# A change to a kernel

A Trainium2 kernel in raw Bass. Each change is traced through the code before it is run; then its result is given, and at the end why.

## The inputs

From the reference program:

~~~python
D_MODEL = 2048
BATCH = 1
SEQ = 256
DEPTH = 2
N_MIXERS = 2
HEAD_DIM = 64
N_HEADS = D_MODEL // HEAD_DIM
SWA_KV_HEADS = 8
SWA_GROUP = N_HEADS // SWA_KV_HEADS
WINDOW = 128
BLOCK = 128
ROPE_THETA = 500000.0
ROT_DIM = HEAD_DIM // 4
D_FF = int(math.ceil((8 * D_MODEL / 3) / 256) * 256)
N_SWA = (DEPTH + 1) // 2
N_FOX = DEPTH // 2
RMS_EPS = 1e-6
kernel_name = "hybrid_swa_sink_fox_swiglu_sandwich"
_drawn_inputs = setup_inputs
def setup_inputs(seed: int = 0) -> dict:
    key = jax.random.key(seed)
    ks = jax.random.split(key, 10)
    f32 = jnp.float32
    x = jax.random.normal(ks[0], (BATCH, SEQ, D_MODEL), f32)
    positions = jnp.broadcast_to(jnp.arange(SEQ, dtype=jnp.int32), (BATCH, SEQ)).astype(jnp.int32)
    norm_gains = 1.0 + 0.05 * jax.random.normal(ks[1], (DEPTH, 4, D_MODEL), f32)
    swa_in_dim = (N_HEADS + 2 * SWA_KV_HEADS) * HEAD_DIM
    swa_w_in = jax.random.normal(ks[2], (N_SWA, D_MODEL, swa_in_dim), f32) * D_MODEL ** -0.5
    swa_sinks = 0.5 * jax.random.normal(ks[3], (N_SWA, N_HEADS), f32)
    swa_w_out = jax.random.normal(ks[4], (N_SWA, N_HEADS * HEAD_DIM, D_MODEL), f32) * (N_HEADS * HEAD_DIM) ** -0.5
    fox_in_dim = 3 * N_HEADS * HEAD_DIM + N_HEADS
    fox_w_in = jax.random.normal(ks[5], (N_FOX, D_MODEL, fox_in_dim), f32) * D_MODEL ** -0.5
    fox_b_f = 2.0 + 0.5 * jax.random.normal(ks[6], (N_FOX, N_HEADS), f32)
    fox_w_out = jax.random.normal(ks[7], (N_FOX, N_HEADS * HEAD_DIM, D_MODEL), f32) * (N_HEADS * HEAD_DIM) ** -0.5
    ffn_w_gate_up = jax.random.normal(ks[8], (DEPTH, D_MODEL, 2 * D_FF), f32) * D_MODEL ** -0.5
    ffn_w_down = jax.random.normal(ks[9], (DEPTH, D_FF, D_MODEL), f32) * D_FF ** -0.5
    return {"x": x, "positions": positions, "norm_gains": norm_gains,
            "swa_w_in": swa_w_in, "swa_sinks": swa_sinks, "swa_w_out": swa_w_out,
            "fox_w_in": fox_w_in, "fox_b_f": fox_b_f, "fox_w_out": fox_w_out,
            "ffn_w_gate_up": ffn_w_gate_up, "ffn_w_down": ffn_w_down}
def setup_inputs(seed=0):
    import zlib
    import numpy as np
    out = dict(_drawn_inputs(seed))
    spreads = {}
    factors = {}
    for name, (base, spread) in spreads.items():
        noise = np.random.default_rng([zlib.crc32(name.encode()), seed]).standard_normal(out[name].shape)
        drawn = base * np.exp(spread * noise) if base else spread * noise
        out[name] = __import__('jax').numpy.asarray(drawn.astype(out[name].dtype))
    for name, factor in factors.items():
        out[name] = (out[name] * factor).astype(out[name].dtype)
    return out
~~~

## The kernel

This version passes the check below. Parts that the changes do not touch are left out, as marked.

~~~python
from contextlib import ExitStack
import concourse.bass as bass
import numpy as np
from concourse import mybir
from concourse.alu_op_type import AluOpType as ALU
F32 = mybir.dt.float32
F32R = mybir.dt.float32r
I32 = mybir.dt.int32
ACT = mybir.ActivationFunctionType
AX = mybir.AxisListType
P = 128
D = 2048
SEQ = 256
NT = SEQ // P
KT = D // P
CH = 512
NC_D = D // CH
DH = 64
NH = D // DH
GH = CH // DH
NG = NH // GH
# ... lines 22 to 25 left out
HALF = ROT // 2
# ... lines 27 to 31 left out
UT = 16
STEPS = NT * UT
RING = 24
STAGE = 8
PAIR = 2
NSTAGE = STAGE // PAIR
LOOP_UNITS = 3
LT = LOOP_UNITS * UT
SWA_UNITS = 2 + NG
FOX_UNITS = 3 * NG
U_SWA = 0
U_SWA_OUT = U_SWA + SWA_UNITS
U_FFN = [U_SWA_OUT + NC_D, 0]
U_FOX = U_FFN[0] + 3 * FG
# ... lines 46 to 53 stand in the diff
X_STEPS = (8, 11, 14, 18)
X_REST_STEPS = (10, 13, 16, 20)
# ... lines 56 to 62 stand in the diff
    if not last:
        return s // UT, s % UT
    if s < 24:
        return s // 12, s % 12
    return (s - 24) // 4, 12 + s % 4
def transposes_in_order():
    number = {}
    def use(*key):
        number[key] = len(number)
# ... lines 72 to 93 stand in the diff
TR = transposes_in_order()
TR_LOOP = TR[("qk", U_FOX + 6, 0)] - TR[("qk", U_FOX + 3, 0)]
def build(nc, x, positions, norm_gains, swa_w_in, swa_sinks, swa_w_out,
          fox_w_in, fox_b_f, fox_w_out, ffn_w_gate_up, ffn_w_down, out):
    with ExitStack() as ctx:
        def sb(name, shape, dt=F32):
            return ctx.enter_context(nc.sbuf_tensor(name, shape, dt))
        def sem(name):
            return ctx.enter_context(nc.semaphore(name))
        ring_hi = sb("ring_hi", [P, RING, CH], F32R)
        ring_lo = sb("ring_lo", [P, RING, CH], F32R)
        stage = sb("stage", [P, STAGE, CH])
        x_sb = sb("x_sb", [P, NT, D])
        a_hi = sb("a_hi", [P, KT, SEQ], F32R)
        a_lo = sb("a_lo", [P, KT, SEQ], F32R)
        ident = sb("ident", [P, P])
        mask = sb("mask", [P, 3, P])
# ... lines 111 to 114 left out
        sinks_p = sb("sinks_p", [P, NH])
        b_f = sb("b_f", [P, NH])
        ones = sb("ones", [P, 1])
        inv_freq = sb("inv_freq", [P, HALF])
        half_pow = sb("half_pow", [P, 1])
        pos_i = sb("pos_i", [P, NT], I32)
        pos_f = sb("pos_f", [P, NT])
        ssq = sb("ssq", [P, NT, NC_D])
        xsq = sb("xsq", [P, NT])
        post_ms = sb("post_ms", [P, NT])
        post_r = sb("post_r", [P, NT])
        pre_ms = sb("pre_ms", [P, NT])
        pre_r = sb("pre_r", [P, NT])
        carrier = sb("carrier", [P, 1])
# ... lines 129 to 136 stand in the diff
        base = arena.manual_sbuf_range[0] if arena.manual_sbuf_range else nc.lookup_mloc(arena).addr
        base = (base + 127) // 4096 * 4096 + 3968 if base % 4096 > 3968 else base // 4096 * 4096 + 3968
        def at(name, offset, shape, dt=F32):
            return nc.alloc_sbuf_tensor_at(name, shape, dt, offset=base + offset)
        o_t = at("o_t", 0, [P, KT, SEQ])
        stg = at("stg", 16 * KB, [P, NT, CH])
# ... lines 143 to 151 stand in the diff
        h_hi = at("h_hi", 0, [P, 4, SEQ], F32R)
        h_lo = at("h_lo", 4 * KB, [P, 4, SEQ], F32R)
        h_sb = at("h_sb", 8 * KB, [P, NT, CH])
        fg_raw = at("fg_raw", 0, [P, KT, NH])
        fg_hi = at("fg_hi", 2 * KB, [P, KT, NH], F32R)
        fg_lo = at("fg_lo", 4 * KB, [P, KT, NH], F32R)
        tri = at("tri", 6 * KB, [P, P])
        fz = at("fz", 7 * KB, [P, 6, NT, NH])
        cum_t = at("cum_t", 9 * KB, [NH, SEQ])
        rope_tmp = at("rope_tmp", 41 * KB, [P, GH, ROT])
        gains_in = at("gains_in", 0, [P, P])
        trig = at("trig", 1 * KB, [P, 8, NT, HALF])
        bank = [ctx.enter_context(nc.psum_tensor(f"bank{b}", [P, CH], F32)) for b in range(8)]
        main = bank[0:4]
        o_ps, tr_ps = bank[2], bank[3]
        s_ps = bank[4:6]
        xt_ps = bank[6:8]
        x_ps = [bank[b] for b in (6, 7, 4, 5)]
        x_loaded = [sem(f"x_loaded{n}") for n in range(NT * NC_D)]
        gains_loaded, pos_loaded, sinks_loaded, bf_loaded, sinks_turned = (
            sem(n) for n in ("gains_loaded", "pos_loaded", "sinks_loaded", "bf_loaded", "sinks_turned"))
        consts_made, gains_tr, gains_made, trig_step, rope_made = (sem(n) for n in ("consts_made", "gains_tr", "gains_made", "trig_step", "rope_made"))
        ident_made, rope_part = sem("ident_made"), sem("rope_part")
        raw_loaded = [sem(f"raw_loaded{k}") for k in range(NSTAGE)]
        hi_ready, lo_ready, tile_used = sem("hi_ready"), sem("lo_ready"), sem("tile_used")
        proj_done, proj_read, roped = sem("proj_done"), sem("proj_read"), sem("roped")
# ... lines 178 to 185 stand in the diff
        ht_done, ht_hi, ht_lo = sem("ht_done"), sem("ht_hi"), sem("ht_lo")
        down_done, y_added, y_squared = sem("down_done"), sem("y_added"), sem("y_squared")
        gb_loaded, post_sum, post_mean, post_rstd = sem("gb_loaded"), sem("post_sum"), sem("post_mean"), sem("post_rstd")
        y_gained, x_new = sem("y_gained"), sem("x_new")
        x_sum = sem("x_sum")
        x_squared, pre_mean, pre_rstd = sem("x_squared"), sem("pre_mean"), sem("pre_rstd")
        xt_done, xt_hi, xt_lo = sem("xt_done"), sem("xt_hi"), sem("xt_lo")
        fg_loaded, fg_hi_made, fg_lo_made, fg_done = sem("fg_loaded"), sem("fg_hi_made"), sem("fg_lo_made"), sem("fg_done")
        zt_read, z_done = sem("zt_read"), sem("z_done")
        fz_dve, fz_act, tri_made, cum_done, cum_made, cum_stored = (sem(n) for n in ("fz_dve", "fz_act", "tri_made", "cum_done", "cum_made", "cum_stored"))
        cum_loaded = [sem(f"cum_loaded{k}") for k in range(4)]
        biased, stored = sem("biased"), sem("stored")
        cum_dram = nc.dram_tensor("cum_scratch", (NH, SEQ), F32, kind="Internal").ap()
        def weights(u, i, pr):
            def cols(w, first, row=0):
# ... lines 201 to 204 left out
            if u < U_FFN[0]:
                G, half = divmod(pr, 2)
# ... lines 207 to 209 left out
            if u < U_FOX or u >= U_FFN[1]:
                layer = 0 if u < U_FOX else 1
                g, part = divmod(u - U_FFN[layer], 3)
# ... lines 213 to 218 left out
            if u < U_FOX_OUT:
                c, part = divmod(u - U_FOX, 3)
                return cols(fox_w_in[0], c * CH + (D, 2 * D, 0)[part] + i * CH)
            return cols(fox_w_out[0], CH * (u - U_FOX_OUT))
        def loads_before(pair):
            turn = pair // NSTAGE + 1
# ... lines 225 to 241 left out
        def tok(t):
            return slice(t * P, (t + 1) * P)
# ... lines 244 to 260 left out
        def ffn_part(u):
            for layer in range(2):
                if U_FFN[layer] <= u < U_FFN[layer] + 3 * FG:
                    return (layer, *divmod(u - U_FFN[layer], 3))
            return None
        def attended(u):
            if 3 <= u <= 6:
                return u - 3
# ... lines 269 to 277 stand in the diff
            return u in (0, 2, 3, 4, 5) or (U_FOX <= u < U_FOX_OUT and (u - U_FOX) % 3 != 1)
        def qk_transposed(u, s):
            if u <= 1:
                return [(0, t) for t in range(NT) if (u, s) == (1, 14 + 6 * t)]
            found = []
            if holds_qk(u) and s == (28 if u == U_FOX else 24 if attended(u) is None else STD["qk0"]):
                found.append((u, 0))
            if holds_qk(u - 1) and s == (LAST if u == U_SWA_OUT or u == U_FOX_OUT else STD)["tr"]:
# ... lines 286 to 314 left out
        def _(sp):
            def load_x(t, q):
                sp.dma_start(x_sb[:, t, col(q)], x[0, tok(t), col(q)]).then_inc(x_loaded[2 * q + t], 16)
            def unit(u, i):
                for pr in range(UT // PAIR):
                    if u == 0:
                        load_x(pr % 2, pr // 2)
                    pair = u * (UT // PAIR) + pr
                    slot = pair % NSTAGE
                    if pair >= NSTAGE:
                        sp.wait_ge(raw_loaded[slot], 16)
                        sp.wait_ge(lo_ready, PAIR * (pair - NSTAGE + 1) + LT * i)
                    to = stage[:, slot * PAIR:(slot + 1) * PAIR, :]
                    if U_SWA_OUT <= u < U_FFN[0]:
                        for a, rows in enumerate(weights(u, i, pr)):
                            sp.dma_start(to[DH * a:DH * (a + 1)], rows).then_inc(raw_loaded[slot], 16)
# ... lines 331 to 333 left out
            for t in range(NT):
                for q in range(NC_D):
                    sp.wait_ge(x_new, 8 * 3 + 4 * t + q + 1)
                    sp.dma_start(out[0, tok(t), col(q)], x_sb[:, t, col(q)]).then_inc(stored, 16)
            sp.wait_ge(stored, 16 * NT * NC_D)
        @block.scalar
        def _(act):
            act.dma_start(gains_in[:, :], norm_gains.rearrange("l g (k p) -> (l g k) p", p=P)).then_inc(gains_loaded, 16)
            def round_tile(u, i, j):
                n = u * UT + j
                pair = n // PAIR
                if j % PAIR == 0:
                    act.wait_ge(raw_loaded[pair % NSTAGE], loads_before(pair) + 16 * LT // STAGE * i)
# ... lines 347 to 350 left out
                if row is None:
                    nc.scalar.activation(ring_hi[:, n % RING, :], src, ACT.Identity).then_inc(hi_ready, 1)
# ... lines 353 to 355 left out
            def x_heads(b, t, q):
                n, ps = x_part(b, t, q)
                act.wait_ge(xt_done, n + 1)
                nc.scalar.activation(a_hi[:, 4 * q:4 * q + 4, tok(t)],
                                     ps[:, :].rearrange("p (k m) -> p k m", k=4), ACT.Identity).then_inc(xt_hi, 1)
            def x_squares(b, t):
                act.wait_ge(xt_done, x_part(b, t, NC_D - 1)[0] + 1)
                nc.scalar.activation(y_sb[:, t, :], x_sb[:, t, :], ACT.Square, accum_out=xsq[:, t:t + 1]).then_inc(x_squared, 1)
            def chunk_squares(t, q):
                nc.scalar.activation(y_sb[:, t, col(q)], x_sb[:, t, col(q)], ACT.Square,
                                     accum_out=ssq[:, t, q:q + 1]).then_inc(x_squared, 1)
            def read_projection(u, i, t):
                wait_swept(act, u, i, t)
                n = out_chunk(u)
                if n is not None:
                    nc.scalar.activation(y_sb[:, t, col(n)], main[t][:, :], ACT.Identity)
                    nc.scalar.activation(main[t][:, :], main[t][:, :], ACT.Square,
                                         accum_out=ssq[:, t, n:n + 1]).then_inc(proj_read, 1)
                    return
                act.wait_ge(pre_rstd, (0 if u < U_FOX else 4) + t + 1)
                if is_v(u):
                    if u > U_FOX + 1:
                        act.wait_ge(pv_done, 2 * (NG + (u - U_FOX) // 3) + 2 * i)
                    dst = v_sb[:, t, :]
                else:
                    before = stg_before(u, t)
                    if before is not None:
                        act.wait_ge(tr_done, before + 1 + TR_LOOP * i)
                    dst = stg[:, t, :]
                src = main[t][:, :]
                if 0 < u < U_FOX and not is_v(u):
                    dst = dst.rearrange("p (h a d) -> p a h d", a=2, d=DH)
                    src = src.rearrange("p (a h d) -> p a h d", a=2, d=DH)
                nc.scalar.activation(dst, src, ACT.Identity, scale=pre_r[:, t:t + 1]).then_inc(proj_read, 1)
# ... lines 390 to 417 stand in the diff
                    for k in range(KT):
                        nc.scalar.activation(fg_hi[:, k, :], fg_raw[:, k, :], ACT.Identity,
                                             scale=g_t[:, 4 * KT + k:4 * KT + k + 1]).then_inc(fg_hi_made, 1)
                if s == FG_STEPS["exp"]:
                    act.wait_ge(fz_dve, 2)
                    nc.scalar.activation(fz[:, 2], fz[:, 1], ACT.Exp).then_inc(fz_act, 1)
                    act.wait_ge(fz_act, 1)
                    nc.scalar.activation(fz[:, 3], fz[:, 2], ACT.Ln, bias=1.0).then_inc(fz_act, 1)
            def unit(u, i):
                ffn = ffn_part(u)
                G = attended(u)
                when = LAST if u in (U_SWA_OUT, U_FOX_OUT) else STD
                first_of_ffn = ffn and ffn[1:] == (0, 0)
                for s in range(STEPS):
# ... lines 432 to 437 left out
                    if ffn is None:
                        if u in (U_SWA_OUT, U_FOX_OUT):
                            for kp, t in LATE_O.get(s, ()):
                                o_heads(0 if u < U_FOX else 1, kp, t)
                            if s == 28:
                                read_projection(u, i, 0)
                        elif u > 0 and s == 16:
                            read_projection(u, i, 0)
# ... lines 446 to 461 stand in the diff
                        if part == 1 and s in (0, 2):
                            t = s // 2
                            wait_swept(act, u - 1, i, t)
                            act.wait_ge(pre_rstd, 2 * (2 * layer + 1) + t + 1)
# ... lines 466 to 469 left out
                        if (part, s) in ((1, 21), (2, 5)):
                            t = 0 if part == 1 else 1
                            act.wait_ge(ht_done, 2 * f + t + 1 + 2 * i)
                            nc.scalar.activation(h_hi[:, :, tok(t)], xt_ps[t][:, :].rearrange("p (k m) -> p k m", k=4),
                                                 ACT.Identity).then_inc(ht_hi, 1)
# ... lines 475 to 492 left out
            def squares_of_y(b, t, n):
                f = (b // 2) * FG - 1
                act.wait_ge(y_added, 8 * f + 4 * t + n + 1)
                nc.scalar.activation(main[n][:, :], y_sb[:, t, col(n)], ACT.Square,
                                     accum_out=ssq[:, t, n:n + 1]).then_inc(y_squared, 1)
# ... lines 498 to 512 left out
        def _(dve):
            def rest_tile(u, i, j):
# ... lines 515 to 517 left out
                src, hi, lo = stage[:, n % STAGE, :], ring_hi[:, n % RING, :].bitcast(F32), ring_lo[:, n % RING, :]
                if row is None:
                    nc.vector.tensor_tensor(lo, src, hi, ALU.subtract).then_inc(lo_ready, 1)
                else:
                    nc.vector.scalar_tensor_tensor(out=lo, in0=src, scalar=g_t[:, row * KT + j:row * KT + j + 1], in1=hi,
                                                   op0=ALU.mult, op1=ALU.subtract).then_inc(lo_ready, 1)
            def x_rests(b, t, q):
                n, ps = x_part(b, t, q)
                dve.wait_ge(xt_hi, n + 1)
                hi = a_hi[:, 4 * q:4 * q + 4, tok(t)].bitcast(F32)
                nc.vector.tensor_tensor(a_lo[:, 4 * q:4 * q + 4, tok(t)], ps[:, :].rearrange("p (k m) -> p k m", k=4),
                                        hi, ALU.subtract).then_inc(xt_lo, 1)
            def x_mean(b, t):
                if b == 0:
                    dve.wait_ge(x_squared, NT * NC_D)
                    nc.vector.tensor_reduce(xsq[:, t:t + 1], ssq[:, t, :], AX.X, ALU.add).then_inc(x_sum, 1)
# ... lines 534 to 536 left out
                nc.vector.tensor_scalar(pre_ms[:, t:t + 1], xsq[:, t:t + 1], 1.0 / D, EPS, ALU.mult, ALU.add).then_inc(pre_mean, 1)
            def y_mean(b, t):
# ... lines 539 to 542 left out
                nc.vector.tensor_reduce(post_ms[:, t:t + 1], ssq[:, t, :], AX.X, ALU.add).then_inc(post_sum, 1)
                dve.wait_ge(post_sum, 2 * (b - 1) + t + 1)
                nc.vector.tensor_scalar(post_ms[:, t:t + 1], post_ms[:, t:t + 1], 1.0 / D, EPS, ALU.mult, ALU.add).then_inc(post_mean, 1)
            def y_gain(b, t, q):
# ... lines 547 to 551 left out
                nc.vector.tensor_tensor(y_sb[:, t, col(q)], y_sb[:, t, col(q)], g_b[:, col(q)], ALU.mult).then_inc(y_gained, 1)
            def residual_sum(b, t, q):
# ... lines 554 to 556 left out
                nc.vector.scalar_tensor_tensor(out=x_sb[:, t, col(q)], in0=y_sb[:, t, col(q)], scalar=post_r[:, t:t + 1],
                                               in1=x_sb[:, t, col(q)], op0=ALU.mult, op1=ALU.add).then_inc(x_new, 1)
            def read_transposed(u, i, t):
                n = TR[("qk", u, t)]
                dve.wait_ge(tr_done, n + 1 + TR_LOOP * i)
# ... lines 562 to 573 stand in the diff
                b = (2 * m + a) % 4
                j = head_slot(G, m, a)
                if G < NG:
                    if G > 0 or m >= 2:
                        dve.wait_ge(pt_done, n - 3 if m >= 2 else GH * G)
                    init = sinks[:, GH * G + 4 * a + m:GH * G + 4 * a + m + 1]
                    add = mask[:, :, :].rearrange("p a b -> p (a b)")
                else:
# ... lines 582 to 618 stand in the diff
                    for k in range(KT):
                        dve.wait_ge(fg_hi_made, k + 1)
                        nc.vector.scalar_tensor_tensor(out=fg_lo[:, k, :], in0=fg_raw[:, k, :],
                                                       scalar=g_t[:, 4 * KT + k:4 * KT + k + 1], in1=fg_hi[:, k, :].bitcast(F32),
                                                       op0=ALU.mult, op1=ALU.subtract).then_inc(fg_lo_made, 1)
                if s == FG_STEPS["copy"]:
                    dve.wait_ge(fg_done, 1)
                    nc.vector.tensor_copy(cum_t[:, :], s_ps[0][0:NH, 0:SEQ]).then_inc(zt_read, 1)
                if s == FG_STEPS["z"]:
# ... lines 628 to 635 left out
                    nc.vector.scalar_tensor_tensor(out=fz[:, 1], in0=fz[:, 0], scalar=-1.0, in1=fz[:, 0],
                                                   op0=ALU.mult, op1=ALU.min).then_inc(fz_dve, 1)
# ... lines 638 to 641 left out
            def read_cumulated():
                dve.wait_ge(cum_done, 1)
                dve.wait_ge(z_done, 1)
                nc.vector.tensor_scalar(cum_t[:, :], s_ps[0][0:NH, 0:SEQ], -1.0 / SCALE, None, ALU.mult).then_inc(cum_made, 1)
            def unit(u, i):
                ffn = ffn_part(u)
                G = attended(u)
                when = LAST if u in (U_SWA_OUT, U_FOX_OUT) else STD
                for s in range(STEPS):
# ... lines 651 to 677 left out
                    if ffn is None:
# ... lines 679 to 682 left out
                        if u in (U_SWA_OUT, U_FOX_OUT):
                            layer = 0 if u < U_FOX else 1
                            for kp, t in LATE_O.get(s, ()):
                                o_rests(layer, kp, t)
                        if U_FOX <= u <= U_FOX + 1:
                            forget_gate(s + STEPS * (u - U_FOX))
# ... lines 689 to 710 stand in the diff
                        if (part, s) in ((1, 17), (2, 1)):
                            t = 0 if part == 1 else 1
                            dve.wait_ge(gate_read, 2 * f + t + 1 + 2 * i)
                            wait_swept(dve, u if part == 1 else u - 1, i, t)
                            nc.vector.scalar_tensor_tensor(out=h_sb[:, t, :], in0=main[2 + t][:, :], scalar=pre_r[:, t:t + 1],
                                                           in1=h_sb[:, t, :], op0=ALU.mult, op1=ALU.mult).then_inc(hidden, 1)
                        if (part, s) in ((1, 22), (2, 6)):
                            t = 0 if part == 1 else 1
                            dve.wait_ge(ht_hi, 2 * f + t + 1 + 2 * i)
                            nc.vector.tensor_tensor(h_lo[:, :, tok(t)], xt_ps[t][:, :].rearrange("p (k m) -> p k m", k=4),
                                                    h_hi[:, :, tok(t)].bitcast(F32), ALU.subtract).then_inc(ht_lo, 1)
# ... lines 722 to 728 left out
            def add_y(u, f, i, g, k):
                t, n = divmod(k, NC_D)
                wait_swept(dve, u, i, t, n)
                dst = y_sb[:, t, col(n)]
                if g == 0:
                    nc.vector.tensor_copy(dst, main[n][:, :]).then_inc(y_added, 1)
                else:
                    dve.wait_ge(y_added, 8 * (f - 1) + k + 1 + 8 * i)
                    nc.vector.tensor_tensor(dst, main[n][:, :], dst, ALU.add).then_inc(y_added, 1)
# ... lines 738 to 768 left out
            nc.vector.tensor_copy(g_t[:, :], tr_ps[:, 0:P]).then_inc(gains_made, 1)
# ... lines 770 to 778 left out
            for h in range(2):
                part = slice(h * HALF, (h + 1) * HALF)
# ... lines 781 to 786 left out
            nc.vector.tensor_copy(sinks_p[:, :].rearrange("p (g m a) -> p g m a", g=NG, a=2),
                                  sinks[:, :].rearrange("p (g a m) -> p g m a", g=NG, a=2)).then_inc(sinks_turned, 1)
# ... lines 789 to 795 left out
        def _(pool):
            nc.gpsimd.memset(ident[:, :], 0.0).then_inc(ident_made, 1)
# ... lines 798 to 817 left out
            def rstd(src, dst, t, meaned, count, done):
                pool.wait_ge(meaned, count)
                nc.gpsimd.tensor_tensor(dst[:, t:t + 1], src[:, t:t + 1], half_pow[:, :], ALU.pow).then_inc(done, 1)
            def post(b, t):
                rstd(post_ms, post_r, t, post_mean, 2 * (b - 1) + t + 1, post_rstd)
            def rope(u, t):
# ... lines 824 to 829 left out
                c = rope_c[:, t, :].unsqueeze(1).to_broadcast([P, GH, ROT])
                s1 = rope_s[:, t, 0:HALF].unsqueeze(1).to_broadcast([P, GH, HALF])
                s2 = rope_s[:, t, HALF:ROT].unsqueeze(1).to_broadcast([P, GH, HALF])
                nc.gpsimd.tensor_tensor(tmp[:, :, 0:HALF], v[:, :, HALF:ROT], s1, ALU.mult)
                nc.gpsimd.tensor_tensor(tmp[:, :, HALF:ROT], v[:, :, 0:HALF], s2, ALU.mult).then_inc(rope_part, 1)
                n = 2 * (2 * r + t)
                pool.wait_ge(rope_part, n + 1)
# ... lines 837 to 850 stand in the diff
            def bias(c, i, j):
                n = GH * c + j
                pool.wait_ge(cum_loaded[j % 4], 16 * (GH // 4 * c + j // 4 + 1) + 16 * (GH // 4) * i)
# ... lines 854 to 871 stand in the diff
            for t in range(NT):
                rstd(pre_ms, pre_r, t, pre_mean, t + 1, pre_rstd)
# ... lines 874 to 885 stand in the diff
                load_gains(2 * layer + 1)
                for b in (2 * layer + 1, 2 * layer + 2):
                    post(b, 0)
# ... lines 889 to 898 left out
                if layer == 0:
# ... lines 900 to 906 left out
                    pool.wait_ge(y_gained, 16)
                    with pool.Fori(0, NG) as c:
                        for j in range(4):
# ... lines 910 to 917 stand in the diff
            def product(dst, hi_a, lo_a, hi_w, lo_w, start, stop):
                nc.tensor.matmul(dst, hi_a, hi_w, start=start, stop=False)
                nc.tensor.matmul(dst, hi_a, lo_w, start=False, stop=False)
                return nc.tensor.matmul(dst, lo_a, hi_w, start=False, stop=stop)
# ... lines 922 to 932 left out
            def free_tr(n, i):
                if n >= 1:
                    pe.wait_ge(tr_read, n + TR_LOOP * i)
            def transpose_qk(u, i, t):
                if u < U_FOX:
                    pe.wait_ge(roped, 2 * max(u - 1, 0) + t + 1)
                else:
                    pe.wait_ge(proj_read, 2 * mixer_unit(u) + t + 1 + 6 * i)
                free_tr(TR[("qk", u, t)], i)
# ... lines 942 to 954 stand in the diff
                if m == 0:
                    pe.wait_ge(tr_read, TR[("qk", qk_unit(G), 1)] + 1 + TR_LOOP * i)
                if n >= 2:
                    pe.wait_ge(row_maxed, n + GH * i)
                b = G if G < NG else m
                for lo, hi, keys in ((0, P, P), (P, SEQ, SEQ)):
                    for a in range(2):
                        rows = slice(DH * a, DH * (a + 1))
                        last = nc.tensor.matmul(s_ps[a][:, lo:lo + keys], q_t[rows, m, lo:hi], k_t[rows, b, 0:keys], start=True, stop=True)
                        if lo:
                            last.then_inc(scored, 1)
# ... lines 966 to 981 stand in the diff
                            pe.wait_ge(pt_read, n + a + 1 + GH * i)
                        v0 = DH * (2 * G + a) if G < NG else DH * (2 * m + a)
                        dst = o_ps[DH * a:DH * (a + 1), SEQ * (m % 2) + P * part:SEQ * (m % 2 + 1)]
                        last = nc.tensor.matmul(dst, v_sb[:, part, v0:v0 + DH], prob_t[:, a, lo:hi], start=part == 0, stop=part == 1)
                if m % 2:
                    last.then_inc(pv_done, 1)
            def qk_unit(G):
                return 2 + G if G < NG else U_FOX + 3 * (G - NG) + 2
# ... lines 990 to 1005 left out
            def cumulate():
                pe.wait_ge(fz_dve, 3)
                pe.wait_ge(tri_made, 2)
                dst = s_ps[0]
                nc.tensor.matmul(dst[0:NH, 0:P], fz[:, 4, 0, :], tri[:, :], start=True, stop=True)
                nc.tensor.matmul(dst[0:NH, P:SEQ], fz[:, 4, 0, :], ones[:, :].to_broadcast([P, P]), start=True, stop=False)
                nc.tensor.matmul(dst[0:NH, P:SEQ], fz[:, 4, 1, :], tri[:, :], start=False, stop=True).then_inc(cum_done, 1)
            def input_block(u, s, t, j, last_order):
# ... lines 1014 to 1016 left out
                if last_order and j % 2 == 0:
                    pe.wait_ge(ot_lo[t], 8 * (0 if u < U_FOX else 1) + j // 2 + 1)
            def accumulator(u, i, t, j):
# ... lines 1020 to 1029 left out
                layer, g, part = ffn
                f = layer * FG + g
                if part < 2:
                    n = 2 * part + t
                    if j == 0:
                        if g > 0:
                            pe.wait_ge(y_added, 8 * (f - 1) + 4 + n + 1 + 8 * i)
                        elif part == 0:
                            pe.wait_ge(proj_read, 2 * mixer_unit(U_FFN[layer] - 1) + t + 1)
# ... lines 1039 to 1048 left out
            def unit(u, i):
# ... lines 1050 to 1052 left out
                when = LAST if last_order else STD
                down = ffn is not None and ffn[2] == 2
                for s in range(STEPS):
# ... lines 1056 to 1062 left out
                    dst = accumulator(u, i, t, j)
                    a_h, a_l, k = (h_hi, h_lo, j % 4) if down else (a_hi, a_lo, j)
                    n_k = 4 if down else KT
                    last = product(dst[:, :], a_h[:, k, tok(t)], a_l[:, k, tok(t)], ring_hi[:, n % RING, :], ring_lo[:, n % RING, :],
# ... lines 1067 to 1069 left out
                    elif k == n_k - 1:
                        if ffn is None:
                            done = proj_done
                        else:
# ... lines 1074 to 1092 stand in the diff
                        if s + STEPS * (u - U_FOX) == FG_STEPS["gate"]:
                            forget_gate()
                        if s + STEPS * (u - U_FOX) == FG_STEPS["turn"]:
                            transpose_gates()
# ... lines 1097 to 1112 left out
            nc.tensor.transpose(tr_ps[:, 0:P], gains_in[:, :], ident[:, :]).then_inc(gains_tr, 1)
# ... lines 1114 to 1127 left out
~~~

## The check

Each version is built for the chip and then run in the instruction-level simulator with its race detector on. The run must end, and the outputs must be finite and agree with the reference within bounds. A version can fail by a data race, a semaphore race, a deadlock, NaN or inf, wrong values, a read of memory that it has not written, or a refusal by the build. The simulator fills memory that was never written with NaN and refuses most reads of bytes that still belong to an earlier tile.

## Change 1, to the kernel above

~~~diff
--- before.py
+++ after.py
@@ -46,8 +46,8 @@
 U_FOX_OUT = U_FOX + FOX_UNITS
 U_FFN[1] = U_FOX_OUT + NC_D
 U_END = U_FFN[1] + 3 * FG
-STD = dict(tr=4, first=6, every=4, o0=18, qk0=21, o1=26)
-LAST = dict(tr=2, first=3, every=3, o0=12, o1=18)
+STD = dict(tr=4, first=6, every=4, norm=4, turn=6, pv=8, qk0=21)
+LAST = dict(tr=4, first=6, every=3, norm=3, turn=5, pv=7)
 HP = GH // 2
 X0_STEPS = (22, 24, 26, 28)
 X0_REST_STEPS = (24, 26, 28, 30)
@@ -56,7 +56,7 @@
 FG_STEPS = dict(split=34, gate=42, copy=44, turn=46, z=48, exp=50, log=52, cumulate=56, read=57)
 EARLY_O = {20 + 2 * kp: kp for kp in range(5)}
 LATE_O = {0: [(5, 0), (0, 1)], 2: [(1, 1)], 4: [(2, 1)], 6: [(3, 1)], 8: [(4, 1)], 10: [(5, 1)],
-          20: [(6, 0), (6, 1)], 24: [(7, 0), (7, 1)]}
+          16: [(6, 0), (6, 1)], 22: [(7, 0), (7, 1)]}
 def step_order(s, first=False, last=False):
     if first:
         return s // 4 % 2, s // 8 * 4 + s % 4
@@ -72,22 +72,14 @@
     for u in range(SWA_UNITS + 1):
         if u in (1, 3, 4, 5, 6):
             use("qk", {1: 0}.get(u, u - 1), 1)
-        if u >= 3:
-            use("o", u - 3, 0)
         if u in (0, 2, 3, 4, 5):
             use("qk", u, 0)
-        if u >= 3:
-            use("o", u - 3, 1)
     for c in range(NG + 1):
         u = U_FOX + 3 * c
         if c > 0:
             use("qk", u - 1, 1)
-            use("o", NG + c - 1, 0)
         if c < NG:
             use("qk", u, 0)
-        if c > 0:
-            use("o", NG + c - 1, 1)
-        if c < NG:
             use("qk", u, 1)
             use("qk", u + 2, 0)
     return number
@@ -129,8 +121,6 @@
         row_mx = sb("row_mx", [P, GH, NT])
         neg_mx = sb("neg_mx", [P, GH, NT])
         den = sb("den", [P, GH, NT])
-        sink_e = sb("sink_e", [P, GH, NT])
-        den_all = sb("den_all", [P, GH, NT])
         rden = sb("rden", [P, GH, NT])
         KB = 1024
         arena = sb("arena", [P, 51 * 1024 // 4])
@@ -143,9 +133,8 @@
         v_sb = at("v_sb", 20 * KB, [P, NT, CH])
         k_t = at("k_t", 24 * KB, [P, GH // 2, SEQ])
         q_t = at("q_t", 28 * KB, [P, GH // 2, SEQ])
-        prob = at("prob", 32 * KB, [P, 4, 3 * P])
-        prob_t = at("prob_t", 38 * KB, [P, 2, 3 * P])
-        rden_w = at("rden_w", 45 * KB, [P, NT, CH // 2])
+        prob = at("prob", 32 * KB, [P, 4, 3 * P + NT])
+        prob_t = at("prob_t", 45 * KB, [P, 2, 3 * P])
         cum_b = at("cum_b", 41 * KB, [P, 4, SEQ])
         y_sb = at("y_sb", 16 * KB, [P, NT, D])
         g_b = at("g_b", 32 * KB, [P, D])
@@ -178,8 +167,7 @@
         tr_done, tr_read = sem("tr_done"), sem("tr_read")
         scored, row_maxed, maxed, exped = sem("scored"), sem("row_maxed"), sem("maxed"), sem("exped")
         pt_done, pt_read, pv_done = sem("pt_done"), sem("pt_read"), sem("pv_done")
-        sink_diff, sink_exp, den_added, den_inverted = (sem(n) for n in ("sink_diff", "sink_exp", "den_added", "den_inverted"))
-        divided, den_wide = sem("divided"), sem("den_wide")
+        sink_set, den_inverted, normed, o_read = (sem(n) for n in ("sink_set", "den_inverted", "normed", "o_read"))
         ot_hi = [sem(f"ot_hi{t}") for t in range(NT)]
         ot_lo = [sem(f"ot_lo{t}") for t in range(NT)]
         gate_done, gate_read, up_done, hidden = sem("gate_done"), sem("gate_read"), sem("up_done"), sem("hidden")
@@ -269,9 +257,18 @@
             if U_FOX + 3 <= u <= U_FOX_OUT and (u - U_FOX) % 3 == 0:
                 return NG + (u - U_FOX) // 3 - 1
             return None
-        def pair_step(when, s, k):
-            m, rest = divmod(s - when["first"], when["every"])
-            return m - k if rest == 0 and 0 <= m - k < HP else None
+        def pair_step(when, s, stage=None):
+            m, rest = divmod(s - when["first"] - (when[stage] if stage else 0), when["every"])
+            return m if rest == 0 and 0 <= m < HP else None
+        def columns(t, sink=False):
+            first = t * (P + 1)
+            return slice(first, first + (t + 1) * P + sink)
+        def outputs_read(G, half):
+            return 2 * (G - G // NG) + half
+        def head_outputs(kp, t):
+            if kp // 2 == NG - 1:
+                return o_ps[:, :].rearrange("p (k m) -> p k m", k=2)[:, :, tok(t)]
+            return o_t[:, 2 * kp:2 * kp + 2, tok(t)]
         def head_slot(G, m, a):
             return 2 * m + a
         def holds_qk(u):
@@ -390,28 +387,33 @@
             def exponentials(G, i, m, a):
                 n = GH * G + 2 * m + a
                 act.wait_ge(maxed, n + 1 + GH * i)
+                sink = G < NG
+                if sink:
+                    act.wait_ge(sink_set, HP * G + m + 1)
                 b = (2 * m + a) % 4
                 j = head_slot(G, m, a)
-                nc.scalar.activation(prob[:, b, 0:P], prob[:, b, 0:P], ACT.Exp, bias=neg_mx[:, j, 0:1],
-                                     accum_out=den[:, j, 0:1])
-                nc.scalar.activation(prob[:, b, P:3 * P], prob[:, b, P:3 * P], ACT.Exp, bias=neg_mx[:, j, 1:2],
-                                     accum_out=den[:, j, 1:2]).then_inc(exped, 1)
-            def sink_terms(G, g4):
-                if G < NG:
-                    act.wait_ge(sink_diff, 2 * G + g4 + 1)
-                    nc.scalar.activation(sink_e[:, 4 * g4:4 * g4 + 4, :], sink_e[:, 4 * g4:4 * g4 + 4, :],
-                                         ACT.Exp).then_inc(sink_exp, 1)
-            def read_spread(G, i, g4):
-                act.wait_ge(tr_done, TR[("o", G, g4)] + 1 + TR_LOOP * i)
+                for t in range(NT):
+                    cols = columns(t, sink)
+                    last = nc.scalar.activation(prob[:, b, cols], prob[:, b, cols], ACT.Exp, bias=neg_mx[:, j, t:t + 1],
+                                                accum_out=den[:, j, t:t + 1])
+                last.then_inc(exped, 1)
+            def read_probabilities(G, i, m):
+                for a in range(2):
+                    act.wait_ge(pt_done, GH * G + 2 * m + a + 1 + GH * i)
+                    nc.scalar.activation(prob_t[:, a, :], xt_ps[a][:, 0:3 * P], ACT.Identity).then_inc(pt_read, 1)
+            def read_output(G, i, g4):
+                act.wait_ge(pv_done, 2 * G + g4 + 1 + 2 * i)
                 first = 4 * (G % NG) + 2 * g4 + 4 * i
-                nc.scalar.activation(o_t[:, bass.ds(first, 2), :], tr_ps[:, :].rearrange("p (k m) -> p k m", k=2),
-                                     ACT.Identity).then_inc(tr_read, 1)
+                nc.scalar.activation(o_t[:, bass.ds(first, 2), :], o_ps[:, :].rearrange("p (k m) -> p k m", k=2),
+                                     ACT.Identity).then_inc(o_read, 1)
             def o_heads(layer, kp, t):
                 G, g4 = divmod(kp, 2)
-                act.wait_ge(divided, 2 * (NG * layer + G) + g4 + 1)
+                if G == NG - 1:
+                    act.wait_ge(pv_done, 2 * (NG * layer + G) + g4 + 1)
+                else:
+                    act.wait_ge(o_read, outputs_read(NG * layer + G, g4) + 1)
                 wait_swept(act, (U_SWA_OUT, U_FOX_OUT)[layer] - 1, 0, t)
-                nc.scalar.activation(a_hi[:, 2 * kp:2 * kp + 2, tok(t)], o_t[:, 2 * kp:2 * kp + 2, tok(t)],
-                                     ACT.Identity).then_inc(ot_hi[t], 1)
+                nc.scalar.activation(a_hi[:, 2 * kp:2 * kp + 2, tok(t)], head_outputs(kp, t), ACT.Identity).then_inc(ot_hi[t], 1)
             def forget_gate(s):
                 if s == FG_STEPS["split"]:
                     act.wait_ge(fg_loaded, 16)
@@ -446,16 +448,18 @@
                         if U_FOX <= u <= U_FOX + 1:
                             forget_gate(s + STEPS * (u - U_FOX))
                     if G is not None:
-                        m = pair_step(when, s, 0)
+                        m = pair_step(when, s, "turn")
+                        if m is not None:
+                            read_probabilities(G, i, m)
+                        m = pair_step(when, s)
                         if m is not None:
                             exponentials(G, i, m, 0)
-                        if s in (when["o0"], when["o1"]):
-                            read_spread(G, i, (when["o0"], when["o1"]).index(s))
-                        m = pair_step(when, s - 1, 0)
+                        m = pair_step(when, s, "pv")
+                        if m in (1, 3) and (G + 1) % NG:
+                            read_output(G, i, m // 2)
+                        m = pair_step(when, s - 1)
                         if m is not None:
                             exponentials(G, i, m, 1)
-                            if m % 2:
-                                sink_terms(G, m // 2)
                     if ffn:
                         layer, g, part = ffn
                         f = layer * FG + g
@@ -562,12 +566,6 @@
                 is_k = u in (0, U_FOX) or (u > U_FOX and (u - U_FOX) % 3 == 0)
                 dst = k_t if is_k else q_t
                 nc.vector.tensor_copy(dst[:, :, tok(t)], tr_ps[:, :].rearrange("p (k m) -> p k m", k=GH // 2)).then_inc(tr_read, 1)
-            def divide_output(G, i, g4):
-                dve.wait_ge(tr_read, TR[("o", G, g4)] + 1 + TR_LOOP * i)
-                dve.wait_ge(pv_done, 2 * G + g4 + 1 + 2 * i)
-                first = 4 * (G % NG) + 2 * g4 + 4 * i
-                o = o_t[:, bass.ds(first, 2), :]
-                nc.vector.tensor_tensor(o, o_ps[:, :].rearrange("p (k m) -> p k m", k=2), o, ALU.mult).then_inc(divided, 1)
             def masked_max(G, i, m, a):
                 n = GH * G + 2 * m + a
                 dve.wait_ge(scored, n + 1 + GH * i)
@@ -582,37 +580,31 @@
                     dve.wait_ge(biased, n - GH * NG + 1 + GH * i)
                     nc.vector.memset(carrier[:, :], 0.0)
                     init = LOWEST
-                    add = prob[:, b, :]
+                    add = None
                 for t, (lo, hi) in enumerate(((0, P), (P, 3 * P))):
-                    last = nc.vector.tensor_tensor_reduce(out=prob[:, b, lo:hi], in0=s_ps[a][:, lo:hi], in1=add[:, lo:hi],
+                    dst = prob[:, b, columns(t)]
+                    last = nc.vector.tensor_tensor_reduce(out=dst, in0=s_ps[a][:, lo:hi], in1=dst if add is None else add[:, lo:hi],
                                                           scale=SCALE, scalar=init, op0=ALU.add, op1=ALU.max,
                                                           accum_out=row_mx[:, j, t:t + 1])
                 last.then_inc(row_maxed, 1)
                 dve.wait_ge(row_maxed, n + 1 + GH * i)
                 nc.vector.tensor_scalar(neg_mx[:, j, :], row_mx[:, j, :], -1.0, None, ALU.mult).then_inc(maxed, 1)
-            def read_probabilities(G, i, m, a):
-                dve.wait_ge(pt_done, GH * G + 2 * m + a + 1 + GH * i)
-                nc.vector.tensor_copy(prob_t[:, a, :], xt_ps[a][:, 0:3 * P]).then_inc(pt_read, 1)
-            def sink_difference(G, g4):
-                if G < NG:
-                    h = GH * G + 4 * g4
-                    dve.wait_ge(maxed, h + 4)
-                    nc.vector.tensor_tensor(sink_e[:, 4 * g4:4 * g4 + 4, :], neg_mx[:, 4 * g4:4 * g4 + 4, :],
-                                            sinks_p[:, h:h + 4].unsqueeze(2).to_broadcast([P, 4, NT]), ALU.add).then_inc(sink_diff, 1)
-            def denominators(G, i, g4):
-                n = 2 * G + g4
-                part = slice(4 * g4, 4 * g4 + 4)
-                dve.wait_ge(exped, GH * G + 4 * g4 + 4 + GH * i)
-                if G < NG:
-                    dve.wait_ge(sink_exp, n + 1)
-                    nc.vector.tensor_tensor(den_all[:, part, :], den[:, part, :], sink_e[:, part, :], ALU.add).then_inc(den_added, 1)
-                    dve.wait_ge(den_added, n + 1)
-                    nc.vector.reciprocal(rden[:, part, :], den_all[:, part, :]).then_inc(den_inverted, 1)
-                else:
-                    nc.vector.reciprocal(rden[:, part, :], den[:, part, :]).then_inc(den_inverted, 1)
+            def normalise(G, i, m):
+                dve.wait_ge(exped, GH * G + 2 * m + 2 + GH * i)
+                pair = slice(2 * m, 2 * m + 2)
+                nc.vector.reciprocal(rden[:, pair, :], den[:, pair, :]).then_inc(den_inverted, 1)
+                dve.wait_ge(den_inverted, HP * G + m + 1 + HP * i)
+                for a in range(2):
+                    p = prob[:, (2 * m + a) % 4, :]
+                    j = head_slot(G, m, a)
+                    for t in range(NT):
+                        last = nc.vector.tensor_scalar(p[:, columns(t)], p[:, columns(t)], rden[:, j, t:t + 1], None, ALU.mult)
+                    last.then_inc(normed, 1)
             def o_rests(layer, kp, t):
                 dve.wait_ge(ot_hi[t], 8 * layer + kp + 1)
-                nc.vector.tensor_tensor(a_lo[:, 2 * kp:2 * kp + 2, tok(t)], o_t[:, 2 * kp:2 * kp + 2, tok(t)],
+                if kp // 2 == NG - 1 and t == 0:
+                    dve.wait_ge(ot_hi[1], 8 * layer + kp + 1)
+                nc.vector.tensor_tensor(a_lo[:, 2 * kp:2 * kp + 2, tok(t)], head_outputs(kp, t),
                                         a_hi[:, 2 * kp:2 * kp + 2, tok(t)].bitcast(F32), ALU.subtract).then_inc(ot_lo[t], 1)
             def forget_gate(s):
                 if s == FG_STEPS["split"]:
@@ -689,22 +681,13 @@
                         if s + STEPS * (u - U_FOX) == FG_STEPS["read"]:
                             read_cumulated()
                     if G is not None:
-                        m = pair_step(when, s, 0)
+                        m = pair_step(when, s, "norm")
+                        if m is not None:
+                            normalise(G, i, m)
+                        m = pair_step(when, s)
                         if m is not None:
                             masked_max(G, i, m, 0)
                             masked_max(G, i, m, 1)
-                            if m % 2:
-                                sink_difference(G, m // 2)
-                        m = pair_step(when, s, 1)
-                        if m is not None:
-                            read_probabilities(G, i, m, 0)
-                            read_probabilities(G, i, m, 1)
-                        m = pair_step(when, s, 2)
-                        if m in (0, 2):
-                            denominators(G, i, m // 2)
-                        m = pair_step(when, s - 1, 2)
-                        if m in (1, 3):
-                            divide_output(G, i, m // 2)
                     if ffn:
                         layer, g, part = ffn
                         f = layer * FG + g
@@ -837,14 +820,13 @@
                 nc.gpsimd.tensor_tensor(v[:, :, 0:ROT], v[:, :, 0:ROT], c, ALU.mult).then_inc(rope_part, 1)
                 pool.wait_ge(rope_part, n + 2)
                 nc.gpsimd.tensor_tensor(v[:, :, 0:ROT], v[:, :, 0:ROT], tmp[:, :, :], ALU.add).then_inc(roped, 1)
-            def widen(G, i, g4):
-                n = 2 * G + g4
-                pool.wait_ge(den_inverted, n + 1 + 2 * i)
-                if n > 0:
-                    pool.wait_ge(tr_done, TR[("o", G, 0) if g4 else ("o", G - 1, 1)] + 1 + TR_LOOP * i)
-                of_heads = rden[:, 4 * g4:4 * g4 + 4, :].rearrange("p j t -> p t j").unsqueeze(3).to_broadcast([P, NT, 4, DH])
-                nc.gpsimd.tensor_tensor(rden_w[:, :, :].rearrange("p t (j d) -> p t j d", d=DH), of_heads,
-                                        ones[:, 0:1].unsqueeze(2).unsqueeze(3).to_broadcast([P, NT, 4, DH]), ALU.mult).then_inc(den_wide, 1)
+            def set_sinks(G, m):
+                h = GH * G + 2 * m
+                if h >= 4:
+                    pool.wait_ge(exped, h - 2)
+                b = 2 * m % 4
+                nc.gpsimd.tensor_copy(prob[:, b:b + 2, P:3 * P + NT:2 * P + 1],
+                                      sinks_p[:, h:h + 2].unsqueeze(2).to_broadcast([P, 2, NT])).then_inc(sink_set, 1)
             def load_cum(c, i, j):
                 pool.dma_start(cum_b[:, j % 4, :], cum_dram[bass.ds(GH * c + j + GH * i, 1), :].to_broadcast([P, SEQ])).then_inc(
                     cum_loaded[j % 4], 16)
@@ -854,18 +836,13 @@
                 pool.wait_ge(pt_done, GH * NG + (n - 3 if j >= 4 else GH * c) + GH * i)
                 cb = cum_b[:, j % 4, :]
                 pb = prob[:, j % 4, :]
-                nc.gpsimd.tensor_tensor(pb[:, 0:P], cb[:, 0:P], mask[:, 0, :], ALU.add)
-                nc.gpsimd.tensor_copy(pb[:, P:2 * P], cb[:, 0:P])
-                nc.gpsimd.tensor_tensor(pb[:, 2 * P:3 * P], cb[:, P:SEQ], mask[:, 2, :], ALU.add).then_inc(biased, 1)
+                later = pb[:, columns(1)]
+                nc.gpsimd.tensor_tensor(pb[:, columns(0)], cb[:, 0:P], mask[:, 0, :], ALU.add)
+                nc.gpsimd.tensor_copy(later[:, 0:P], cb[:, 0:P])
+                nc.gpsimd.tensor_tensor(later[:, P:SEQ], cb[:, P:SEQ], mask[:, 2, :], ALU.add).then_inc(biased, 1)
                 if j + 4 < GH:
                     pool.wait_ge(biased, n + 1 + GH * i)
                     load_cum(c, i, j + 4)
-            def widen_looped(c, g4):
-                pool.wait_ge(den_inverted, 2 * NG + g4 + 1 + 2 * c)
-                pool.wait_ge(tr_done, TR[("o", NG, 0)] + 1 + TR_LOOP * c if g4 else TR[("qk", U_FOX + 2, 0)] + 1 + TR_LOOP * c)
-                of_heads = rden[:, 4 * g4:4 * g4 + 4, :].rearrange("p j t -> p t j").unsqueeze(3).to_broadcast([P, NT, 4, DH])
-                nc.gpsimd.tensor_tensor(rden_w[:, :, :].rearrange("p t (j d) -> p t j d", d=DH), of_heads,
-                                        ones[:, 0:1].unsqueeze(2).unsqueeze(3).to_broadcast([P, NT, 4, DH]), ALU.mult).then_inc(den_wide, 1)
             def load_gains(b):
                 layer, which = divmod(b - 1, 2)
                 pool.dma_start(g_b[:, :], norm_gains[layer, 2 * which + 1, :].partition_broadcast(P)).then_inc(gb_loaded, 16)
@@ -874,12 +851,13 @@
             pool.wait_ge(rope_made, 2)
             for u in (0, 2, 3, 4, 5, 6):
                 if u >= 3:
-                    widen(u - 3, 0, 0)
+                    set_sinks(u - 3, 2)
+                    set_sinks(u - 3, 3)
                 if u < 6:
                     rope(u, 0)
-                if u >= 3:
-                    widen(u - 3, 0, 1)
-                if u < 6:
+                    if u >= 2:
+                        set_sinks(u - 2, 0)
+                        set_sinks(u - 2, 1)
                     rope(u, 1)
             for layer in range(2):
                 pool.wait_ge(pv_done, 2 * NG * (layer + 1))
@@ -910,8 +888,6 @@
                             load_cum(0, c, j)
                         for j in range(GH):
                             bias(0, c, j)
-                        for g4 in range(2):
-                            widen_looped(c, g4)
                         pool.wait_ge(biased, GH * c + GH)
         @block.tensor
         def _(pe):
@@ -942,13 +918,6 @@
                 src = stg[:, t, :]
                 for k in range(GH // 2):
                     last = nc.tensor.transpose(tr_ps[:, k * P:(k + 1) * P], src[:, k * P:(k + 1) * P], ident[:, :])
-                last.then_inc(tr_done, 1)
-            def spread_denominators(G, i, g4):
-                pe.wait_ge(den_wide, 2 * G + g4 + 1 + 2 * i)
-                free_tr(TR[("o", G, g4)], i)
-                for k in range(2):
-                    for t in range(NT):
-                        last = nc.tensor.transpose(tr_ps[:, (2 * k + t) * P:(2 * k + t + 1) * P], rden_w[:, t, k * P:(k + 1) * P], ident[:, :])
                 last.then_inc(tr_done, 1)
             def scores(G, i, m):
                 n = GH * G + 2 * m
@@ -966,16 +935,19 @@
             def transpose_p(G, i, m):
                 for a in range(2):
                     n = GH * G + 2 * m + a
-                    pe.wait_ge(exped, n + 1 + GH * i)
+                    pe.wait_ge(normed, n + 1 + GH * i)
                     if n >= 2:
                         pe.wait_ge(pt_read, n - 1 + GH * i)
                     for k in range(3):
-                        last = nc.tensor.transpose(xt_ps[a][:, k * P:(k + 1) * P], prob[:, (2 * m + a) % 4, k * P:(k + 1) * P], ident[:, :])
+                        last = nc.tensor.transpose(xt_ps[a][:, k * P:(k + 1) * P], prob[:, (2 * m + a) % 4, k * P + (k > 0):][:, 0:P], ident[:, :])
                     last.then_inc(pt_done, 1)
             def times_v(G, i, m):
                 n = GH * G + 2 * m
-                if m % 2 == 0 and n > 0:
-                    pe.wait_ge(divided, n // 4 + 2 * i)
+                if m == 2 and (G + 1) % NG == 0:
+                    for t in range(NT):
+                        pe.wait_ge(ot_lo[t], 8 * (G // NG) + 7)
+                elif m % 2 == 0 and n > 0:
+                    pe.wait_ge(o_read, outputs_read(G, m // 2) + 2 * i)
                 for part, (lo, hi) in enumerate(((0, 2 * P), (2 * P, 3 * P))):
                     for a in range(2):
                         if part == 0:
@@ -1074,19 +1046,15 @@
                             done = (gate_done, up_done, down_done)[ffn[2]]
                         last.then_inc(done, 1)
                     if G is not None:
-                        m = pair_step(when, s, 0)
+                        m = pair_step(when, s)
                         if m is not None:
                             scores(G, i, m)
-                        m = pair_step(when, s, 2)
+                        m = pair_step(when, s, "pv")
                         if m is not None:
                             times_v(G, i, m)
-                        m = pair_step(when, s, 1)
+                        m = pair_step(when, s, "turn")
                         if m is not None:
                             transpose_p(G, i, m)
-                        if s == when["o0"]:
-                            spread_denominators(G, i, 0)
-                        if s == when["o1"]:
-                            spread_denominators(G, i, 1)
                     if ffn is None:
                         for v, t in qk_transposed(u, s):
                             transpose_qk(v, i, t)
~~~

### Trace

1. Hunks, in order.
- STD/LAST: new offsets norm, turn, pv; LATE_O moves kp 6, 7 to steps 16, 22.
- TR: "o" entries dropped; TR_LOOP shrinks.
- sink_e, den_all, rden_w dropped; prob grows to [P,4,386]; prob_t moves to 45 KB.
- New semaphores: sink_set, normed, o_read.
- Helpers pair_step, columns, outputs_read, head_outputs (o_ps, bank 2, for the last group).
- ACT: Exp covers a sink column; reads xt_ps (banks 6, 7) into prob_t and o_ps into o_t; o_heads waits change.
- DVE: divide_output and the sink and denominator steps dropped; normalise added; extra wait in o_rests.
- Pool: widen dropped; set_sinks added; bias uses columns().
- PE: spread_denominators dropped; transpose_p waits normed; times_v waits o_read or ot_lo.

2. Space. prob takes 4·386·4 = 6176 B, 32768..38944, inside g_b's range and below cum_b at 41984. prob_t takes 3072 B, 46080..49152, above cum_b's end at 46080. Does it leave the 52224 B arena? Only if the base shift exceeds 3072 B. Lines 111 to 114 are left out, so the shift cannot be formed and no finding rests on it.

3. Columns. columns(0) = 0:128, sink at 128; columns(1) = 129:385, sink at 385. `P:3 * P + NT:2 * P + 1` = 128:386:257 gives 128 and 385. The transposes start at 0, 129, 257 with width 128, skipping both sinks. FoX reads only columns that bias writes, so no g_b byte is read as prob. sinks_p[h], h = 8G+2m+a, equals `sinks[GH*G + 4*a + m]`, the initial value of the max; den therefore gains exp(sink − max). normalise scales each query row by rden[:, j, t]. The values agree.

4. Legality. Pool touches SBUF only. The Trainium skill, "PSUM — Partial Sum Buffer", lets ScalarE read PSUM and allows VectorE one PSUM tensor input; o_rests has one, o_ps. Offsets such as 129 are whole fp32 elements.

5. set_sinks. Pool order gives sink_set = 4G+m+1, as exponentials waits. Can it overwrite a sink that Exp still uses? (0,0), (0,1) write fresh slots 0..3. (0,2), h=4, waits `exped` 2: heads 0, 1, slots 0, 1. (3,3), h=30, waits 28: heads 26, 27, slots 2, 3. The increment sits on the second Exp; the same PSUM page states ScalarE's queue is strict FIFO. normalise and the transposes may still be working on that slot, on disjoint bytes. sinks_p is first read after rope(2,0); the wait on sinks_turned and rope's first waits are left out.

6. STD schedule: scores 6, 10, 14, 18; normalise 10, 14, 18, 22; transposes 12, 16, 20, 24; times_v 14, 18, 22, 26.
- normalise(0) needs exped 8G+2, from ACT steps 6, 7.
- masked_max(2) at 14 needs pt_done n−3, from PE step 12.
- Exp(2) at 14 needs set_sinks(G,2), released at step 7; Exp(3) at 18 needs exped 8G+4, step 11.
- rope(u,0) follows, ahead of qk0 = 21; set_sinks(G+1,1) needs exped 8G+8, step 19, then rope(u,1).
Every wait points to an earlier or equal step on the producer; no cycle forms.

7. LAST schedule: scores 6, 9, 12, 15; normalise 9, 12, 15, 18; transposes 11, 14, 17, 20; times_v 13, 16, 19, 22. ACT step 16, o_heads(6), waits pv_done 7: times_v(1) at PE step 16, needing pt_read from ACT step 14. exponentials(3,1) comes after it in step 16 and is needed at DVE step 18. PE step 19 waits `ot_lo[t]` 7, from DVE step 16. ACT step 22 waits pv_done 8: PE step 22, needing ACT step 20. j = 12 and 14 first run at steps 24 and 26, after kp 6 and 7 exist. Layer 1 repeats with 15 and 16.

8. Bank 2. read_output runs for G = 0, 1, 2, 4, 5, 6. times_v waits: (0,2) → 1; (1,0) → 2; (3,0) → 6; (4,0) → 6; (4,2) → 7; (7,0) → 12; each equals the reads made before it, and 2·i matches two reads per trip. o_heads waits 2G+g4+1 in layer 0 and 6+2G+g4+1 in layer 1, at most 12. Can ACT and DVE read o_ps together? ot_hi[1] counts kp 0..7 in order, so `dve.wait_ge(ot_hi[1], 8 * layer + kp + 1)` holds (kp,0) until both ACT reads end, and (kp,1) has that wait by itself. PE rewrites the bank at m = 2 only after both ot_lo. After kp 7, input_block at j = 14 waits ot_lo[t] 8 for both t, before the FFN uses main[2].

9. Banks 6, 7 and prob_t. transpose_p waits `pt_read` n−1, the read of head n−2 from the same bank; ACT waits pt_done n+1. Can ACT overwrite prob_t[:, a] while times_v(m−1) reads it? That call is issued at step 10+4m (STD) or 10+3m (LAST), before the transposes at 12+4m or 11+3m. The Trainium skill, "TensorE: Matmul & The Clock Gate", states matmuls start and end in program order and a transpose is a matmul, so pt_done covers it.

10. den, rden, prob. reciprocal waits exped 8G+2m+2; the scaling waits den_inverted 4G+m+1+4i, one increment per call; normed rises twice per call, meeting n+1. The next group's Exp rewrites den behind maxed, which lies behind `pt_done` 8G (SWA) or biased, itself behind pt_done (FoX), hence behind normed. The next reciprocal into rden lies behind the same chain.

11. Removed waits. divided is replaced by o_read, pv_done and ot_lo. tr_read is now raised by DVE alone; TR_LOOP = 4: (+3,0), (+3,1), (+5,0), (+5,1). widen's waits guarded its read of rden and its write of rden_w, both gone. o_t's first FoX write, over fg_raw, waits pv_done 9, which lies behind biased and the cumulated gates. g_b's load still waits pv_done 8·(layer+1), behind every Exp and sink write.

12. Weighing. No fault is certain on the printed lines: counts agree on first, middle and last groups, and neither schedule has a cycle. The riskiest new access is the shared read of o_ps by ACT and DVE, closed by the ot_hi[1] wait in o_rests and the ot_lo waits in times_v. Next is the strided sink write, closed by `pool.wait_ge(exped, h - 2)` and disjoint columns. The remaining doubt lies with sinks_turned and the arena end, both decided in left-out lines. The version is expected to pass.

Verdict before the run: it passes the check (chance of passing: 80 in 100).

### Result

The version passed the check. It also gave the right result on a Trainium2 chip.

## Why change 1 passed

A near version failed with a data race:

~~~text
PsumBankConflict: PSUM bank conflict (core 0): DVE READ(bank2) and the earlier Activation READ(bank2) both use PSUM bank 2, partitions 0-31, and nothing orders them: the earlier instruction is Activation instruction #261 and engine DVE is only synchronized with Activation instructions through #260.
Prior Instruction I-2166 : ACT Activation wait:S[tile_used]>=96 out=[dt.float32r@a_hi_set+3200:[[4096, 128], [256, 2], [1, 128]]] in=[dt.float32@bank2_set+128:[[512, 128], [256, 2], [1, 128]], 0, 1, 0] func=ActivationFunctionType.Identity  update:S[ot_hi1]++1
[cut]
~~~

From that version to this one:

~~~diff
--- before.py
+++ after.py
@@ -603,4 +603,6 @@
             def o_rests(layer, kp, t):
                 dve.wait_ge(ot_hi[t], 8 * layer + kp + 1)
+                if kp // 2 == NG - 1 and t == 0:
+                    dve.wait_ge(ot_hi[1], 8 * layer + kp + 1)
                 nc.vector.tensor_tensor(a_lo[:, 2 * kp:2 * kp + 2, tok(t)], head_outputs(kp, t),
                                         a_hi[:, 2 * kp:2 * kp + 2, tok(t)].bitcast(F32), ALU.subtract).then_inc(ot_lo[t], 1)
~~~

The riskiest place is the last group, where `head_outputs` returns a view of `o_ps` (bank 2), so ScalarE (`o_heads`) and VectorE (`o_rests`) both read that bank. The Trainium skill, "PSUM — Partial Sum Buffer", states that two engines on one bank × quadrant collide, read against read and on disjoint columns included. The message applies the same rule.

In the near version's message, I-2166 writes `a_hi_set+3200` = 12·256 + 128, reads `bank2_set+128` and raises `ot_hi1`. That is `o_heads` for kp 6, t 1, likely layer 0 (`tile_used` 96 = 6 units · 16). The DVE instruction is not printed. It is likely `o_rests` for kp 6, t 0, whose only wait there was `ot_hi[0]`; this orders it after #260, likely the t 0 read, and not after #261. The two read different columns of the bank: 0:128 and 256:384 against 128:256 and 384:512.

The added `dve.wait_ge(ot_hi[1], 8 * layer + kp + 1)` holds the t 0 read until the second ScalarE read has completed: 7 and 8 in layer 0, 15 and 16 in layer 1. For t 1 the ordinary wait is that same one. PE's rewrite at m = 2 waits `ot_lo[t]` 7 (15 in layer 1) for both t. The near version on a chip: not run.

The trace in hindsight. Step 8 decided it: it asked whether ACT and DVE can read `o_ps` together and closed the question with the `ot_hi[1]` wait, the line the near version lacked.

Steps 2 and 5 left two doubts on left-out lines: the arena end after `prob_t` (3072 B of margin) and the wait on `sinks_turned`. Steps 7 and 8 rested in part on the unprinted call sites of `step_order` and `input_block`. The simulator run reported no fault at any of these, and the run on the chip gave the right result.

To carry over. When a change makes ScalarE and VectorE read a result straight from one PSUM bank instead of an SBUF copy, check that each VectorE read waits for every ScalarE read of that bank × quadrant that can be in flight, not only the one that produced its other operand. Disjoint columns and read-only access do not prevent the collision.
